# A change to a kernel

A Trainium2 kernel in raw Bass. Each change is traced through the code before it is run; then its result is given, and at the end why.

## The inputs

From the reference program:

~~~python
D_MODEL = 1024
BATCH = 1
SEQ = 1024
DEPTH = 1
D_MIX = D_MODEL
SSM_WIDTH = D_MIX // 2
SSM_GROUP = 16
SSM_GROUPS = SSM_WIDTH // SSM_GROUP
SSM_STATE = 64
MLA_HEADS = 4
QK_NOPE = 128
QK_ROPE = 64
QK_DIM = QK_NOPE + QK_ROPE
V_HEAD = 128
MLA_WIDTH = MLA_HEADS * V_HEAD
Q_LORA = 256
KV_LORA = 128
PLE_DIM = 256
ROPE_THETA = 10000.0
Q_BLOCK = 128
LN_EPS = 1e-5
RMS_EPS = 1e-6
DT_MIN = 1e-3
DT_MAX = 1e-1
MAX_POS_OFFSET = 4096
DEEPNORM_ALPHA = (2 * DEPTH) ** 0.25
DEEPNORM_BETA = (8 * DEPTH) ** -0.25
IN_SPLITS = (SSM_WIDTH, SSM_WIDTH, Q_LORA, KV_LORA, QK_ROPE, MLA_WIDTH)
D_IN = sum(IN_SPLITS)
IN_SPLIT_POINTS = tuple(int(v) for v in np.cumsum(IN_SPLITS)[:-1])
GRID_W = 64
HEAD_DIM = 64
N_HEADS_DIL = 8
N_HEADS_NA = 8
WIDTH_DIL = N_HEADS_DIL * HEAD_DIM
WIDTH_NA = N_HEADS_NA * HEAD_DIM
DIL_PATTERNS = ((128, 1), (512, 4), (2048, 16))
QUERY_BLOCK = 64
NA_ROWS_MAX = 8
NA_COLS = 16
T5_BUCKETS = 32
T5_MAX_DISTANCE = 1024
D_FF = 2816
CONV_WIDTH = 3
def setup_inputs(seed=0):
    out = dict(first_inputs(seed))
    for name, value in second_inputs(seed + 1).items():
        if name != "x":
            out[name + "_2"] = value
    return out
def setup_inputs(seed=0):
    import zlib
    import numpy as np
    out = dict(_drawn_inputs(seed))
    spreads = {}
    factors = {'a_re': 64.0,
     'a_im': 64.0,
     'log_dt': 64.0,
     'b_re': 64.0,
     'b_im': 64.0,
     'c_re': 64.0,
     'c_im': 64.0,
     'b_glu': 8.0,
     'q_norm_g': 8.0,
     'kv_norm_g': 8.0,
     'g_mix_2': 8.0,
     'g_ffn_2': 3.758,
     'conv_b_2': 8.0,
     'g_final_2': 2.704}
    for name, (base, spread) in spreads.items():
        noise = np.random.default_rng([zlib.crc32(name.encode()), seed]).standard_normal(out[name].shape)
        drawn = base * np.exp(spread * noise) if base else spread * noise
        out[name] = __import__('jax').numpy.asarray(drawn.astype(out[name].dtype))
    for name, factor in factors.items():
        out[name] = (out[name] * factor).astype(out[name].dtype)
    return out
~~~

## The kernel

This version passes the check below. Parts that the changes do not touch are left out, as marked.

~~~python
import math
from contextlib import ExitStack
import numpy as np
import concourse.bass as bass
from concourse import mybir
F32 = mybir.dt.float32
I32 = mybir.dt.int32
F32R = mybir.dt.float32r
ALU = mybir.AluOpType
ACT = mybir.ActivationFunctionType
P = 128
SEQ = 1024
D = 1024
FT = D // P
# ... lines 15 to 50 left out
def program(nc, t, out):
    with ExitStack() as ctx:
        sems = {}
        def S(name):
            name = ONE_COUNT.get(name, (name, 0))[0]
            if name not in sems:
                sems[name] = ctx.enter_context(nc.semaphore(name))
            return sems[name]
# ... lines 59 to 145 left out
        V_ROWS = {A: page(a, 4).rearrange("p (s d) -> p s d", s=8) for A, a in (("dil", 38), ("na", 28))}
# ... lines 147 to 225 left out
        BL = rounded_pages("branch_low", (28, 29, 30, 31, 16, 17, 18, 19), 8)
# ... lines 227 to 262 left out
        def attention_pe(pe, A, bufs, items, per_turn, turns, before):
            SBUF, PTB = bufs
            n, step, used = len(items), 0, 0
            for what in steps_of(items, per_turn, turns):
# ... lines 267 to 271 left out
                if isinstance(what, str):
# ... lines 273 to 277 left out
                    continue
# ... lines 279 to 309 left out
        def attention_dve(dve, A, bufs, items, per_turn, turns, scale, before):
            SBUF, PTB = bufs
            n, step, used = len(items), 0, 0
            for what in steps_of(items, per_turn, turns):
# ... lines 314 to 316 left out
                if isinstance(what, str):
# ... lines 318 to 323 left out
                    continue
# ... lines 325 to 410 left out
        def dl_pe(pe):
            for u in range(DL_UNITS + DL_OUT):
                if u < DL_UNITS:
                    hp, b = divmod(u, 8)
                    first = dl_window(b)[0]
# ... lines 416 to 420 left out
                    for i in range(2):
                        h = slice(64 * i, 64 * i + 64)
                        pe.matmul(ps[:, 2 * (u % 2) + i, 0:256], DQ[h, hp, b * P:(b + 1) * P],
                                  DK[h, hp, first:first + 256], start=True, stop=True)
# ... lines 425 to 504 left out
        def dl_act(act):
            for u in range(DL_UNITS + DL_OUT):
# ... lines 507 to 521 left out
                if o >= 0 and o % 4 == 3:
                    hp, half = divmod(o // 4, 2)
                    act.wait_ge(S("dil_out"), o + 1)
                    act.activation(OAT[:, hp, BANK * half:BANK * (half + 1)].rearrange("p (b j r) -> p b r j", b=4, r=4),
# ... lines 526 to 537 left out
        def na_unit(u):
            hp, m = divmod(u, 8)
            first = max(m - 1, 0)
            return hp, m, 8 * first, min(m + 2, 8) - first
# ... lines 542 to 619 left out
        def na_act(act, then):
            for u in range(NA_UNITS + OUT_LAG):
# ... lines 622 to 642 left out
                if o >= 0 and o % 4 == 3:
                    hp, half = divmod(o // 4, 2)
                    act.wait_ge(S("na_out"), o + 1)
                    act.activation(by_tile(ONT[:, hp, :])[:, 4 * half:4 * half + 4],
# ... lines 647 to 733 left out
        FINAL_TILES = [(k, 0) for k in range(4)] + [(k, 1) for k in (4, 5, 6, 7, 0, 1, 2, 3)] + [(k, 0) for k in range(4, 8)]
# ... lines 735 to 764 left out
        def final_add_dve(dve, q):
            h, first = FINAL_TILES[q][1], q in (1, 5)
            dve.wait_ge(S("norm_square"), squares_to("final", 0) + q + 1)
            y = half_of(TEMPS_4[2], h)
            if not first:
                dve.wait_ge(S("tile_added"), FINAL_ADDED + (q - 1 if q < 4 else q - 2))
            dve.tensor_tensor(y, FINAL_SQUARES[0] if first else y, FINAL_SQUARES[q % 4], ALU.add)\
# ... lines 772 to 1046 left out
        class Blocks:
            def __init__(self, base, first, order, tile0, sum0, dve, dve0, act, act0):
                self.base, self.first, self.order = base, first, order
                self.at = {x: i for i, x in enumerate(self.order)}
                self.tiles, self.sums, self.paired = tile0 + 2 * first, sum0, base == B_WOUT2
# ... lines 1052 to 1055 left out
            def summed(self, n, s):
                if self.paired:
                    return self.sums + 4 * (n // 2) + n % 2 + {3: 1, 2: 3}[s]
                return self.sums + 2 * (n - self.first) + {3: 1, 2: 2}[s]
            def all_done(self):
                return self.tiles + len(self.order)
        def in_turn(first, end):
            order = []
            for n in range(first, end):
                order += [(n, p) for p in (1, 6, 2, 7, 5, 4)]
                if n > first:
# ... lines 1067 to 1098 left out
        IN = Blocks(B_IN, 0, in_turn(0, N_PAIRS), 0, 0, in_dve, 0, in_act, 0)
# ... lines 1100 to 1113 left out
        def parts_before(X):
            return nth(X.base + 2 * X.first - 1) + 1
# ... lines 1116 to 1147 left out
        DOWN_AT = {x: i for i, x in enumerate(DOWN_STEPS)}
# ... lines 1149 to 1174 left out
        def down_split(s):
            if s < POOL_STEPS:
                return S("w_split"), nth(B_DOWN) + s + 1
# ... lines 1178 to 1189 left out
        def _(sp):
# ... lines 1191 to 1250 left out
            def slot_free(b):
# ... lines 1252 to 1254 left out
                if KINDS[o - B_WOUT] == "summed":
                    X = UP if o >= B_UP else OUT if o >= B_WOUT2 else IN
                    n, half = divmod(o - X.base, 2)
                    return "w_split", parts_before(X) + X.at[n, 4 if half else 3] + 1
                return ("w_split" if KINDS[o - B_WOUT] == "split" else "raw_used"), nth(o) + 1
            def stage(b0, per, its, srcs):
# ... lines 1261 to 1264 left out
                if its > 1:
                    kinds = KINDS[b0 - B_WOUT:b0 - B_WOUT + per]
                    more = {"w_split": kinds.count("split"), "raw_used": kinds.count("raw")}
# ... lines 1268 to 1317 left out
            def values_near(first, sets, token, landed):
                sp.dma_start(DV_NEAR[:, first:first + sets, :],
# ... lines 1320 to 1343 left out
            def na_bias(hp):
                for i in range(2):
                    for r in range(16):
                        first = min(max(r - 4, 0), 8)
                        src = bass.AP(t["rpb"].tensor, (15 * (2 * hp + i) + r - first) * P + 48, [[1, 8], [P, 8], [1, 24]])
                        sp.dma_start(NB[8 * r:8 * r + 8, hp % 2, i, 0, 8 - first:16 - first, :], src)\
# ... lines 1350 to 1375 left out
            sp.wait_ge(S("branch_tile"), 2)
# ... lines 1377 to 1420 left out
        def _(pool):
# ... lines 1422 to 1491 left out
            for half in range(2):
                pool.dma_start(page(46)[64 * half:64 * half + 64, :], KR[0:64, :]).then_inc(S("kr_landed"), 16)
                pool.dma_start(page(47)[64 * half:64 * half + 64, :], KR[64:128, :]).then_inc(S("kr_landed"), 16)
# ... lines 1495 to 1517 left out
            def first_low(j):
                b = B_WOUT + 2 * j
                pool.wait_ge(S("w_high"), j + 1)
                pool.tensor_tensor(w_parts_1(b)[1], ring[:, b % RING, :], w_parts_1(b)[0].bitcast(F32), ALU.subtract)\
                    .then_inc(S("w_split"), 1)
# ... lines 1523 to 1530 left out
            def split(b, i=0, per=0):
# ... lines 1532 to 1557 left out
                pool.tensor_tensor(low, raw, high.bitcast(F32), ALU.subtract).then_inc(S("w_split"), 1)
# ... lines 1559 to 1591 left out
            def branch_first(u):
# ... lines 1593 to 1603 left out
                if step % 4 == 3:
                    ins.then_inc(S("w_high" if step < 4 else "w_split"), 1)
            def split_sums(X, free):
                split0 = parts_before(X)
                for s, (n, p) in enumerate(X.order):
                    parts, src = block_parts(X, s), block_weights(X, n, p)
                    pool.wait_ge(S("w_high"), split0 + s + 1)
                    pool.tensor_tensor(parts[:, BANK:], src, parts[:, 0:BANK].bitcast(F32), ALU.subtract)\
                        .then_inc(S("w_split"), 1)
                    a11, a21, a22, s2 = (block_weights(X, n, x) for x in (1, 5, 4, 6))
                    if p == 1:
                        second = X.base + 2 * n + 1
                        pool.wait_ge(S(f"w_landed{second % RING}"), 16 * (second // RING + 1))
                        pool.wait_ge(S("w_split"), split0 + s + 1)
                        pool.tensor_tensor(a11, a11, a21, ALU.subtract).then_inc(S("block_sum"), 1)
                    if p == (2 if X is OUT else 1):
# ... lines 1620 to 1624 left out
                        else:
                            pool.wait_ge(S("block_dve"), X.dve["s4", n - 1] if n > X.first else free)
# ... lines 1627 to 1641 left out
            for s in range(POOL_STEPS):
                high = W_DOWN[s % 4]
                pool.wait_ge(S("w_high"), down_high_done(s))
                pool.tensor_tensor(half_of(high, 1), down_weights(*DOWN_STEPS[s]), half_of(high, 0).bitcast(F32), ALU.subtract)\
                    .then_inc(S("w_split"), 1)
        @block.scalar
        def _(act):
# ... lines 1649 to 1853 left out
            act.wait_ge(S("gains_made"), 1)
            for what in MIX_ACT:
                if what == "root":
                    root_mix()
                elif what == "dist":
                    distances()
                elif what == "copy":
                    act.wait_ge(S("norm_spread"), norms_to("rms_mix"))
                    act.activation(quarters(RSTD_MIX), ps[:, 0:4, 0:256], ACT.Copy).then_inc(S("norm_stat_read"), 1)
                else:
                    (biased if what[0] == "y" else mixed_high)(what[1])
            act.dma_start(x_spill, HV).then_inc(S("spilled"), 16)
            def values_out(A):
                for j in range(2):
                    act.wait_ge(S(f"{A}_v_tiles"), 2 * j + 2)
                    act.activation(V_ROWS[A][:, 2 * j:2 * j + 2, :], ps[:, 2 * j:2 * j + 2, :], ACT.Copy)\
                        .then_inc(S(f"{A}_v_act"), 1)
                act.wait_ge(S(f"{A}_v_act"), 2)
                act.wait_ge(S(f"{A}_v_dve"), 2)
                act.dma_start(values_dram[A == "na"].rearrange("(s p) d -> p s d", p=P), V_ROWS[A])\
                    .then_inc(S(f"{A}_v_in_dram"), 16)
            def part_high(X, s):
                n, p = X.order[s]
                if s >= 6:
                    act.wait_ge(S("tile_done"), X.tiles + s - 5)
                elif X is OUT:
                    act.wait_ge(S("branch_tile"), 7 if s < 2 else 8)
                elif X is IN and s < 2:
                    act.wait_ge(S("w_used"), B_WOUT + whole(B_V2 + 2) + 1)
                elif X is IN and s < 4:
                    act.wait_ge(S("na_v_tiles"), 8)
                elif X is IN:
                    act.wait_ge(S("h_split"), FT + 4)
                elif s >= 2:
                    act.wait_ge(S("tile_done"), X.tiles - (1 if s < 4 else 0))
                b = X.base + 2 * n + (p == 4)
                if p in (1, 2, 4):
                    act.wait_ge(S(f"w_landed{b % RING}"), 16 * (b // RING + 1))
                elif p in (6, 7):
                    act.wait_ge(S("block_sum"), X.summed(n, 3 if p == 7 else 2))
                else:
                    act.wait_ge(S("block_dve"), X.dve["s4" if p == 3 else "s1", n])
                act.activation(block_parts(X, s)[:, 0:BANK], block_weights(X, n, p), ACT.Copy).then_inc(S("w_high"), 1)
            def partial(X, n, p, dst, before):
                act.wait_ge(S("tile_done"), X.done(n, p))
                if before:
                    act.wait_ge(S("block_dve"), before)
                act.activation(dst, ps[:, up_bank(n), :], ACT.Copy, scale=in_scale(n) if X is IN else 1.0)\
                    .then_inc(S("block_act"), 1)
            def gate_t_high(i, last):
                act.wait_ge(S("block_dve"), IN.dve[f"t{i}", last])
                act.activation(TG_HIGH[i - 1], TG_SUM[i - 1], ACT.Copy).then_inc(S("h_high"), 1)
            def second_first(n):
                act.wait_ge(S("tile_done"), IN.done(n, 4))
                if n < N_PAIRS - 4:
                    act.wait_ge(S("gates_out"), 32 * n)
                elif n == N_PAIRS - 4:
                    act.wait_ge(S("na_v_in_dram"), 16)
                elif n == N_PAIRS - 2:
                    ada_read(32, N_LATE)
                dst, order = in_place(n, 1, 0)
                act.activation(dst, order(ps[:, up_bank(n), :]), ACT.Sigmoid if n < N_GATES else ACT.Copy, scale=in_scale(n))\
                    .then_inc(S("block_act"), 1)
            def sigmoid(x, ready):
                act.wait_ge(S("block_dve"), ready)
# ... lines 1919 to 1929 stand in the diff
            part_high(IN, 1)
# ... lines 1931 to 1937 stand in the diff
                n, p = IN.order[s - 1]
                if p == 1:
# ... lines 1940 to 1945 stand in the diff
                elif p == 7:
                    partial(IN, n, 7, U3_G, IN.dve["c22", n - 1] if n else None)
                elif p == 4:
                    second_first(n)
                if s + 5 < n_parts:
                    part_high(IN, s + 5)
                if p == 4 and n < N_GATES:
                    sigmoid(GT[:, 1, BANK:], IN.dve["c22", n])
                elif p == 3 and n < N_GATES:
                    sigmoid(GT[:, 0, :], IN.dve["c12", n])
            dl_act(act)
            na_act(act, lambda u: branch_high(u // 4 - 1) if u in (4, 8, 12, 16) else None)
            for k in range(4, FT):
                act.wait_ge(S("na_out_read"), 2 * (k - 3))
                branch_high(k)
            for k in range(4):
                act.wait_ge(S("gate_used"), k + 1)
                act.activation(HH[k][:, 0:BANK], MRG[:, k, 0:BANK], ACT.Copy).then_inc(S("h_high"), 1)
                act.wait_ge(S("block_dve"), OUT.dve["t1", k])
                act.activation(HH[k][:, BANK:], MRG[:, k, 0:BANK], ACT.Copy).then_inc(S("h_high"), 1)
            for k in range(4, 7):
                high(k, "gate_used", k + 1, MRG)
            act.wait_ge(S("w_split"), parts_before(OUT))
            part_high(OUT, 0)
            part_high(OUT, 1)
            act.wait_ge(S("branch_tile"), 8)
            part_high(OUT, 2)
            for i in range(2):
                act.dma_start(X3[:, 4 * i:4 * i + 4, :], x_spill[:, 4 * i:4 * i + 4, :]).then_inc(S("back"), 16)
            high(7, "gate_used", 8, MRG)
            for s in range(3, 6):
                part_high(OUT, s)
            act.wait_ge(S("block_dve"), OUT.dve["t4", 7])
            act.activation(OUT_T2, quarter(MRG, 1, 1), ACT.Copy).then_inc(S("h_high"), 1)
            act.activation(OUT_T3, quarter(MRG, 0, 1), ACT.Copy).then_inc(S("h_high"), 1)
            part_high(OUT, 6)
            act.activation(quarter(MRG_R, 0, 0), quarter(MRG, 1, 0), ACT.Copy).then_inc(S("h_high"), 1)
            act.wait_ge(S("gains_made"), 2)
            squares = 0
            for s in range(7, len(OUT.order)):
                part_high(OUT, s)
                if s >= 17 and squares < 4:
                    act.wait_ge(S("x3_ready"), squares + 1)
                    square_act(act, "rms_ffn", squares, lambda k: X3[:, OUT_TILES[k], :], TEMPS_5)
                    squares += 1
            for k in range(squares, FT):
                act.wait_ge(S("x3_ready"), k + 1)
                if k == FT - 2:
                    act.activation(stat[:, 0:1], eps[:, 0:1], ACT.Sqrt)
                square_act(act, "rms_ffn", k, lambda k: X3[:, OUT_TILES[k], :], TEMPS_5)
            act.dma_start(x_spill, X3).then_inc(S("spilled"), 16)
            root_act(act, "rms_ffn", TEMPS_5, 1)
            for k in range(FT):
                act.wait_ge(S("norm_scaled"), tiles_to("rms_ffn", k + 1))
                act.activation(HH[k], HV2[:, k, :], ACT.Identity, scale=gains[:, 8 + k:9 + k], bias=ada[:, 24 + k:25 + k])\
                    .then_inc(S("h_high"), 1)
            for k in range(FT):
                act.activation(HV2[:, k, :], HV2[:, k, :], ACT.Identity, scale=gains[:, 8 + k:9 + k],
                               bias=ada[:, 24 + k:25 + k]).then_inc(S("norm_ready"), 1)
            def down_high(s):
                p, j = DOWN_STEPS[s]
                if s < 4:
                    act.wait_ge(S("tile_done"), UP.tiles + len(UP.order) - 6 + s + 1)
                else:
                    act.wait_ge(S("down_used"), s - 3)
                if p in (1, 2, 4):
                    act.wait_ge(*down_landed(down_load(p, j)))
                else:
# ... lines 2014 to 2026 left out
            def centre(n, half, src):
                if n > 0:
                    act.wait_ge(S("ffn_ready"), n)
                act.activation(UPB[:, half, :], src, ACT.Identity, scale=one(conv, n + (2 + half) * N_UP),
                               bias=one(conv, n + (6 + half) * N_UP)).then_inc(S("block_act"), 1)
# ... lines 2032 to 2046 left out
            for half in range(2):
                act.wait_ge(S("tile_done"), UP_TILE + half + 1)
                centre(0, half, two(2 * half))
            t_high(2)
            act.wait_ge(S("spilled"), 32)
            act.wait_ge(S("w_split"), parts_before(UP))
            part_high(UP, 0)
            t_high(3)
            part_high(UP, 1)
            gelu(0)
            part_high(UP, 2)
            part_high(UP, 3)
            act.wait_ge(S("tile_done"), UP_TILE + 3)
            centre(1, 0, two(4))
            part_high(UP, 4)
            part_high(UP, 5)
            for s in range(1, len(UP.order) + 1):
# ... lines 2064 to 2070 left out
                elif p == 4:
                    partial(UP, n, 4, UPC[:, 1, 0:BANK], UP.dve["right_g", n - 1] if n > FIRST else None)
                    if s + 5 < len(UP.order):
                        part_high(UP, s + 5)
                    gate_centre(n)
                    continue
                if s + 5 < len(UP.order):
                    part_high(UP, s + 5)
# ... lines 2079 to 2128 left out
        def _(dve):
# ... lines 2130 to 2283 left out
            for half in range(2):
                if half:
                    skip()
                qs = slice(half * PAIRS // 2, (half + 1) * PAIRS // 2)
# ... lines 2288 to 2294 left out
                for q in range(PAIRS // 2):
                    at = half * PAIRS // 2 + q
# ... lines 2297 to 2301 left out
                dve.wait_ge(S("scanned"), PAIRS * (half + 1))
# ... lines 2303 to 2460 left out
                dve.tensor_tensor(HL[k], H4[:, k % 4, :], HH[k].bitcast(F32), ALU.subtract).then_inc(S("h_split"), 1)
            for what in MIX_DVE:
                if what == "mean":
                    mean_square()
                elif what == "rstd":
                    rstd_mix()
                else:
                    {"z": scaled, "m": mixed_norm, "l": low_mix}[what[0]](what[1])
            def low(base, src, ready=None, tiles=range(FT)):
                for k in tiles:
                    if ready:
                        ready(k)
                    dve.wait_ge(S("h_high"), base + k + 1)
                    dve.tensor_tensor(HL[k], src(k), HH[k].bitcast(F32), ALU.subtract)\
                        .then_inc(S("h_split"), 1)
            def values_out(A):
                for j in range(2, 4):
                    dve.wait_ge(S(f"{A}_v_tiles"), 2 * j + 2)
                    dve.tensor_copy(V_ROWS[A][:, 2 * j:2 * j + 2, :], ps[:, 2 * j:2 * j + 2, :]).then_inc(S(f"{A}_v_dve"), 1)
            def sum_1(X, n):
                a21, a22 = block_weights(X, n, 5), block_weights(X, n, 4)
                dve.wait_ge(S("block_sum"), X.summed(n, 3))
                dve.tensor_tensor(a21, a21, a22, ALU.add).then_inc(S("block_dve"), 1)
            def sum_4(X, n):
                a12, s2 = block_weights(X, n, 2), block_weights(X, n, 6)
                dve.wait_ge(S("w_split"), parts_before(X) + X.at[n, 2] + 1)
                dve.wait_ge(S("block_sum"), X.summed(n, 2))
                dve.tensor_tensor(a12, a12, s2, ALU.subtract).then_inc(S("block_dve"), 1)
            def c_sum(X, n, p, out_, t, part, given):
                dve.wait_ge(S("tile_done"), X.done(n, p))
                dve.wait_ge(S("block_act"), X.act[given, n])
                dve.tensor_tensor(out_[:, t * BANK:(t + 1) * BANK], ps[:, up_bank(n) + (1 if p == 2 else 2), :],
                                  part, ALU.add).then_inc(S("block_dve"), 1)
            def in_sum(n, p, i, t, part, given):
                dve.wait_ge(S("tile_done"), IN.done(n, p))
                dve.wait_ge(S("block_act"), IN.act[given, n])
                dst, order = in_place(n, i, t)
                x = order(ps[:, up_bank(n) + (1 if p == 2 else 2), :])
                if in_scale(n) == 1.0:
                    ins = dve.tensor_tensor(dst, x, order(part), ALU.add)
                else:
                    ins = dve.scalar_tensor_tensor(dst, x, in_scale(n), part, ALU.mult, ALU.add)
                ins.then_inc(S("block_dve"), 1)
            def late_sum(i):
                x = late_slot(i)
                rows = x.rearrange("p (k n) -> p k n", k=FT)
                dve.wait_ge(*T(f"late_landed{i % 4}", 16 * (i // 4 + 1)))
                tt(rows, rows, csilu[:].unsqueeze(2).to_broadcast((P, FT, P)), ALU.mult)
                for w in (512, 256):
                    tt(x[:, 0:w], x[:, 0:w], x[:, w:2 * w], ALU.add)
                dve.tensor_tensor(x[:, 0:P], x[:, 0:P], x[:, P:2 * P], ALU.add).then_inc(S("late_summed"), 1)
            def gate_t(i, x, terms):
                for j, (op, y) in enumerate(terms):
                    dve.tensor_tensor(TG_SUM[i - 1], x if j == 0 else TG_SUM[i - 1], y.bitcast(F32), op)\
                        .then_inc(S("block_dve"), 1)
                    dve.wait_ge(S("block_dve"), IN.dve[f"t{i}", j])
            def gate_t_low(at, i):
                dve.wait_ge(S("h_high"), FT + at)
                dve.tensor_tensor(TG_LOW[i - 1], TG_SUM[i - 1], TG_HIGH[i - 1].bitcast(F32), ALU.subtract)\
                    .then_inc(S("h_split"), 1)
            def branch_low(k):
                dve.wait_ge(S("h_high"), H_BRANCH + k + 1)
                dve.tensor_tensor(BL[k], OAT[:, k, :] if k < 4 else ONT[:, k - 4, :], BH[k].bitcast(F32),
                                  ALU.subtract).then_inc(S("h_split"), 1)
# ... lines 2525 to 2535 stand in the diff
            gate_t_low(3, 1)
            for i in range(4):
                late_sum(i)
            values_out("na")
            sum_1(IN, 0)
            sum_4(IN, 0)
            gate_t_low(4, 4)
            dve.wait_ge(S("dil_v_in_dram"), 16)
            in_sum(0, 2, 0, 0, P1_G, "p1")
            sum_1(IN, 1)
            in_sum(0, 5, 1, 1, U3_G, "u3")
            for n in range(1, N_PAIRS):
                sum_4(IN, n)
                in_sum(n - 1, 3, 0, 1, U2_G, "u2")
                if n < N_PAIRS - 4:
                    dve.wait_ge(S("gates_out"), 32 * n)
                elif n == N_PAIRS - 4:
                    dve.wait_ge(S("na_v_in_dram"), 16)
                elif n == N_PAIRS - 2:
                    dve.wait_ge(S("raw_used"), 16 + N_LATE)
                in_sum(n, 2, 0, 0, P1_G, "p1")
                if n + 1 < N_PAIRS:
                    sum_1(IN, n + 1)
                in_sum(n, 5, 1, 1, U3_G, "u3")
                if n < 13:
                    late_sum(n + 3)
# ... lines 2562 to 2573 stand in the diff
            def out_t(what, dst, a, b):
                dve.tensor_tensor(dst, a, b, ALU.subtract).then_inc(S("block_dve"), 1)
                dve.wait_ge(S("block_dve"), OUT.dve[what])
            def out_sum(n, p, what, tile, t):
                dve.wait_ge(S("tile_done"), OUT.done(n, p))
                first = {"b": "p1", "u3": "c22", "c12": "u2"}
                if what in first:
                    dve.wait_ge(S("block_dve"), OUT.dve[first[what], n])
                m, bank = 2 * n + tile, up_bank(n) + {1: 0, 6: 0, 7: 0, 4: 0, 2: 1, 5: 2, 3: 2}[p]
                x = X3[:, m, t * BANK:(t + 1) * BANK]
                dve.scalar_tensor_tensor(x, ps[:, bank, :], ada[:, 16 + m:17 + m], x, ALU.mult, ALU.add)\
                    .then_inc(S("block_dve"), 1)
                if what in ("c21", "c12"):
                    dve.wait_ge(S("block_dve"), OUT.dve[what, n])
                    dve.sem_inc(S("x3_ready"), 1)
            def merged(m):
                a, b, bank = MRG[:, m, :], GT[:, m % 2, :], 4 * (m % 2)
                dve.wait_ge(S(f"landed{m // 4}"), 32)
                dve.wait_ge(S(f"landed{2 + m % 2}"), 16 + 16 * (m // 2 + 1))
                dve.wait_ge(S("branch_tile"), m + 1)
                dve.tensor_tensor(a, a, two(bank), ALU.mult).then_inc(S("branch_read"), 1)
                dve.tensor_tensor(b, b, two(bank + 2), ALU.mult).then_inc(S("branch_read"), 1)
                dve.wait_ge(S("branch_read"), 2 * m + 2)
                dve.tensor_tensor(a, a, b, ALU.add).then_inc(S("gate_used"), 1)
            def quarter_t1_low(k):
                out_low(("t1", k), HL[k][:, BANK:], MRG[:, k, 0:BANK], HH[k][:, BANK:])
            def later_sums(k):
                b11, b12 = MRG[:, k - 4, 0:BANK], MRG[:, k - 4, BANK:]
                b21, b22 = MRG[:, k, 0:BANK], MRG[:, k, BANK:]
                out_t(("t3", k), b12, b22, b12)
                out_t(("t2", k), b22, b22, b11)
                out_t(("t4", k), b21, b21, b22)
            for k in range(4):
                merged(k)
                if k:
                    quarter_t1_low(k - 1)
                out_low(("b", k), HL[k][:, 0:BANK], MRG[:, k, 0:BANK], HH[k][:, 0:BANK])
                out_t(("t1", k), MRG[:, k, 0:BANK], MRG[:, k, BANK:], MRG[:, k, 0:BANK])
            for k in range(4, FT):
                if k == 7:
                    sum_1(OUT, 0)
                merged(k)
                if k == 7:
                    sum_1(OUT, 1)
                if k == 4:
                    quarter_t1_low(3)
                out_low(("b", k), HL[k], MRG[:, k, :], HH[k])
                later_sums(k)
            out_low(("t2", 0), quarter(MRG_R, 1, 1), quarter(MRG, 1, 1), OUT_T2)
            dve.wait_ge(S("back"), 32)
            out_sum(0, 1, "p1", 0, 0)
            out_sum(1, 1, "p1", 0, 0)
            out_low(("t3", 0), quarter(MRG_R, 0, 1), quarter(MRG, 0, 1), OUT_T3)
            out_sum(0, 6, "u2", 0, 1)
            out_low(("t4", 0), quarter(MRG_R, 1, 0), quarter(MRG, 1, 0), quarter(MRG_R, 0, 0))
            out_sum(1, 6, "u2", 0, 1)
            for n in (0, 1):
                out_sum(n, 5, "c22", 1, 1)
            for n in (0, 1):
                out_sum(n, 7, "u3", 1, 1)
                sum_4(OUT, n)
            for g in (0, 2):
                if g:
                    for n in (g, g + 1):
                        out_sum(n, 5, "c22", 1, 1)
# ... lines 2639 to 2668 left out
            def taps(n, half, src):
                y = UPB[:, half, :]
                dve.wait_ge(S("block_act"), centred_up(n, half))
                dve.scalar_tensor_tensor(y[:, 1:], src[:, :SEQ - 1], one(conv, n + (half * N_UP)), y[:, 1:],
                                         ALU.mult, ALU.add).then_inc(S("block_dve"), 1)
                dve.wait_ge(S("block_dve"), UP.dve["left_" + "vg"[half], n])
                dve.scalar_tensor_tensor(y[:, :SEQ - 1], src[:, 1:], one(conv, n + ((4 + half) * N_UP)),
# ... lines 2676 to 2745 left out
            for half in range(2):
                taps(0, half, two(2 * half))
# ... lines 2748 to 2802 left out
            for j in range(DOWN_PAIRS):
# ... lines 2804 to 2806 left out
                first, second = sorted(DOWN_AT[p, j] for p in (3, 7))
                down_low(first)
# ... lines 2809 to 2839 left out
        def _(pe):
# ... lines 2841 to 3095 left out
            def split_with_ada(base, a0, done, free, before, high, low, first, ready, columns):
                for m in range(first, 8):
                    n = nth(base + 2 * m)
                    pe.wait_ge(S("w_split"), n + 1)
# ... lines 3100 to 3105 left out
                    if base == B_WPG and m == FT - 1:
                        by_halves(2, *w_parts_1(base + 2 * m), high, low, "w_used", columns[m], done)
                        continue
# ... lines 3109 to 3113 left out
            for m in range(2):
                pe.wait_ge(S("w_split"), nth(B_WPG + 2 * m) + 1)
# ... lines 3116 to 3166 left out
            def values(A, base):
# ... lines 3168 to 3176 left out
                    return mm
                for b in range(4):
                    pe.wait_ge(S("w_split"), nth(base + b) + 1)
                    if A == "dil" and b == 0:
                        for k in range(2):
                            pe.wait_ge(S("norm_ready"), y_ready(k, "h"))
                            for t in range(8):
                                products_of(b, k, t, ((0, HH), (2, HH)))
                        for k in range(2):
                            pe.wait_ge(S("h_split"), k + 1)
                            for t in range(8):
                                products_of(b, k, t, ((0, HL),))
                        continue
                    for k in range(2):
                        if A == "dil":
                            pe.wait_ge(S("h_split"), 2 * b + k + 1)
                        for t in range(8):
                            if A == "na" and b == 0 and k == 0 and t % 2 == 0:
                                pe.wait_ge(S("dil_v_act" if t < 4 else "dil_v_dve"), t // 2 % 2 + 1)
                            mm = products_of(b, k, t, ((0, HH), (0, HL), (2, HH)))
                            if b == 3 and k == 1:
                                mm.then_inc(S(f"{A}_v_tiles"), 1)
            values("dil", B_V1)
            values("na", B_V2)
            def block_input(X, p, k):
                if p < 4:
                    t_ = slice(BANK, PAGE) if p == 3 else slice(0, BANK)
                    return [x[k if p == 1 else 4 + k][:, t_] for x in (HH, HL)]
                i = 3 if p == 4 else p - 5
                return [x[i][:, k, :] for x in ((T_HIGH, T_LOW) if X is UP else (TG_HIGH, TG_LOW))]
            def block_products(X, inputs, free):
                for s, (n, p) in enumerate(X.order):
                    pe.wait_ge(S("w_split"), parts_before(X) + s + 1)
                    if n == X.first and p >= 4:
                        pe.wait_ge(S("h_split"), inputs[p])
                    if p == 1:
                        if n < X.first + 2:
                            pe.wait_ge(*free[n - X.first])
                        else:
                            pe.wait_ge(S("block_act"), X.act["c21", n - 2])
                    elif p in (2, 5):
                        if n >= X.first + 2:
                            pe.wait_ge(S("block_dve"), X.dve["c11" if p == 2 else "c12", n - 2])
                    elif p == 3:
                        pe.wait_ge(S("block_dve"), X.dve["c22", n])
                    else:
                        pe.wait_ge(S("block_act"), X.act[{6: "p1", 7: "u2", 4: "u3"}[p], n])
                    o = ps[:, up_bank(n) + (1 if p == 2 else 2 if p in (3, 5) else 0), :]
                    parts = block_parts(X, s)
                    for k in range(4):
                        high, low = block_input(X, p, k)
                        for q, (at, x) in enumerate(((0, high), (0, low), (BANK, high))):
                            mm = pe.matmul(o, parts[:, at + k * P:at + (k + 1) * P], x,
                                           start=p in (1, 2, 5) and k == 0 and q == 0, stop=k == 3 and q == 2,
                                           skip_group_check=True)
                            if X is IN and s == 0 and k == 0 and q == 0:
                                mm.then_inc(S("w_used"), 1)
                    mm.then_inc(S("tile_done"), 1)
                    if X is IN and p == 7:
                        for i in late_columns(n):
                            pe.wait_ge(S("late_summed"), i + 1)
                            pe.matmul(ps[:, 3, i:i + 1], late_slot(i)[:, 0:P], ones[:, 0:1], start=True, stop=True)\
                                .then_inc(S("raw_used"), 1)
            block_products(IN, {7: FT + 1, 6: FT + 2, 5: FT + 3, 4: FT + 4},
                           ((S("na_v_act"), 2), (S("na_v_dve"), 2)))
# ... lines 3242 to 3260 stand in the diff
                        for nt in range(2):
                            mm = pe.matmul(ps[:, bank + k // 4 * 2 + nt, :], high_low[w_][:, k * P:(k + 1) * P],
                                           x_[k][:, nt * BANK:(nt + 1) * BANK],
# ... lines 3264 to 3270 stand in the diff
            def out_input(p, k):
                if p < 4:
                    t_ = slice(BANK, PAGE) if p == 3 else slice(0, BANK)
                    return [x[k if p == 1 else 4 + k][:, t_] for x in (HH, HL)]
                if p == 5:
                    return HH[k][:, BANK:], HL[k][:, BANK:]
                if p == 4:
                    return MRG_R[:, k, 0:BANK], MRG_R[:, 4 + k, 0:BANK]
                return (OUT_T2[:, k, :], MRG_R[:, 4 + k, BANK:]) if p == 6 else (OUT_T3[:, k, :], MRG_R[:, k, BANK:])
            for s, (n, p) in enumerate(OUT.order):
                pe.wait_ge(S("w_split"), parts_before(OUT) + s + 1)
                given = {6: ("p1", n), 7: ("u2", n), 4: ("u3", n), 3: ("c22", n),
                         1: ("c21", n - 2), 2: ("b", n - 2), 5: ("c12", n - 2)}[p]
                if given[1] >= 0:
                    pe.wait_ge(S("block_dve"), OUT.dve[given])
                o = ps[:, up_bank(n) + {1: 0, 6: 0, 7: 0, 4: 0, 2: 1, 5: 2, 3: 2}[p], :]
                parts = block_parts(OUT, s)
                if n == 1 and p == 1:
                    pe.wait_ge(S("branch_read"), 16)
                for k in range(4):
                    if n == 0:
                        part = {1: ("b", k), 2: ("b", 4 + k), 3: ("b", 4 + k), 5: ("t1", k),
                                6: ("t2", 0), 7: ("t3", 0), 4: ("t4", 0)}[p]
                        pe.wait_ge(S("h_split"), OUT_PART[part])
                    high, low = out_input(p, k)
                    for q, (at, x) in enumerate(((0, high), (0, low), (BANK, high))):
                        mm = pe.matmul(o, parts[:, at + k * P:at + (k + 1) * P], x,
                                       start=p in (1, 2, 5) and k == 0 and q == 0, stop=k == 3 and q == 2,
                                       skip_group_check=True)
                mm.then_inc(S("tile_done"), 1)
            pe.wait_ge(S("x3_ready"), 5)
            sum_pe(pe, "rms_ffn", TEMPS_5)
            def up_first():
                for m in range(2):
                    pe.wait_ge(S("w_split"), nth(B_UP + m) + 1)
                    for k in range(FT):
                        pe.wait_ge(S("h_high"), H_FFN + k + 1)
                        for i, w_ in enumerate(w_parts_up(m)):
                            for nt in range(2):
                                mm = pe.matmul(ps[:, 2 * m + nt, :], w_[:, k * P:(k + 1) * P],
                                               HH[k][:, nt * BANK:(nt + 1) * BANK], start=k == 0 and i == 0, stop=False)
                    mm.then_inc(S("up_low_used"), 1)
                for k in range(FT):
                    pe.wait_ge(S("h_split"), H_FFN + k + 1)
                    for m in range(2):
                        for nt in range(2):
                            mm = pe.matmul(ps[:, 2 * m + nt, :], w_parts_up(m)[0][:, k * P:(k + 1) * P],
                                           HL[k][:, nt * BANK:(nt + 1) * BANK], start=False, stop=k == FT - 1)
                            if k == FT - 1 and m and nt == 0:
                                mm.then_inc(S("w_used"), 1)
                        if k == FT - 1:
                            mm.then_inc(S("tile_done"), 1)
                pe.wait_ge(S("norm_scaled"), tiles_to("rms_ffn", FT))
            up_first()
            for half in range(2):
                n = nth(B_UP + 2 + half)
                pe.wait_ge(S("w_split"), n + 1)
                products(4 + 2 * half, *w_parts_up(2 + half), HH, HL, "w_used").then_inc(S("tile_done"), 1)
            block_products(UP, {5: H_UP + 1, 6: H_UP + 2, 7: H_UP + 3, 4: H_UP + 4},
                           tuple((S("block_dve"), UP.dve["right_g", i]) for i in range(2)))
            def down(s, m):
                p = DOWN_STEPS[s][0]
                weights, x = W_DOWN[s % 4], A_DOWN[s % 4]
                for q, (w_, x_) in enumerate(((0, 0), (0, 1), (1, 0))):
# ... lines 3335 to 3366 left out
def kernel(**inputs):
# ... lines 3368 to 3424 left out
    times = sum(((a % dil == 0) & (a <= win // 2)).astype(int) for win, dil in ((128, 1), (512, 4), (2048, 16)))
# ... lines 3426 to 3456 left out
~~~

## The check

Each version is built for the chip and then run in the instruction-level simulator with its race detector on. The run must end, and the outputs must be finite and agree with the reference within bounds. A version can fail by a data race, a semaphore race, a deadlock, NaN or inf, wrong values, a read of memory that it has not written, or a refusal by the build. The simulator fills memory that was never written with NaN and refuses most reads of bytes that still belong to an earlier tile.

## Change 1, to the kernel above

~~~diff
--- before.py
+++ after.py
@@ -1919,11 +1919,11 @@
                 act.activation(x, x, ACT.Sigmoid).then_inc(S("block_act"), 1)
             def branch_high(k):
                 act.activation(BH[k], OAT[:, k, :] if k < 4 else ONT[:, k - 4, :], ACT.Copy).then_inc(S("h_high"), 1)
+            gate_t_high(3, 2)
             act.wait_ge(S("spilled"), 16)
             act.wait_ge(S("dist_in_dram"), 16)
-            gate_t_high(3, 2)
+            values_out("dil")
             gate_t_high(2, 1)
-            values_out("dil")
             gate_t_high(1, 1)
             act.wait_ge(S("w_split"), parts_before(IN))
             part_high(IN, 0)
@@ -1931,7 +1931,6 @@
             values_out("na")
             part_high(IN, 2)
             part_high(IN, 3)
-            gate_t_high(4, 1)
             act.wait_ge(S("dil_v_in_dram"), 16)
             n_parts = len(IN.order)
             for s in range(1, n_parts + 1):
@@ -1940,6 +1939,7 @@
                     partial(IN, n, 1, P1_G, IN.dve["c11", n - 1] if n else None)
                     if n == 0:
                         part_high(IN, 4)
+                        gate_t_high(4, 1)
                         part_high(IN, 5)
                 elif p == 6:
                     partial(IN, n, 6, U2_G, IN.dve["c12", n - 1] if n else None)
@@ -2525,11 +2525,11 @@
             sub, add = ALU.subtract, ALU.add
             high_, low_ = ({(k, t_): quarter(x, k, t_) for k in range(2) for t_ in range(2)} for x in H_ALL)
             dve.wait_ge(S("h_split"), FT)
+            gate_t(3, high_[1, 1].bitcast(F32), ((sub, high_[0, 1]), (add, low_[1, 1]), (sub, low_[0, 1])))
+            values_out("dil")
             dve.wait_ge(S("spilled"), 16)
-            gate_t(3, high_[1, 1].bitcast(F32), ((sub, high_[0, 1]), (add, low_[1, 1]), (sub, low_[0, 1])))
             gate_t(2, TG_SUM[2], ((add, high_[0, 0]), (add, low_[0, 0])))
             gate_t_low(1, 3)
-            values_out("dil")
             gate_t(1, high_[1, 1].bitcast(F32), ((sub, TG_SUM[1]), (add, low_[1, 1])))
             gate_t(4, high_[1, 0].bitcast(F32), ((sub, TG_SUM[1]), (add, low_[1, 0])))
             gate_t_low(2, 2)
@@ -2562,12 +2562,12 @@
             in_sum(N_PAIRS - 1, 3, 0, 1, U2_G, "u2")
             dl_dve(dve)
             na_dve(dve, lambda u: branch_low(u // 4 - 1) if u in (7, 11, 15, 19) else None)
+            for k in range(4, FT):
+                branch_low(k)
             dve.wait_ge(S("ada_read"), 4)
             tt(ada[:, 32:48], ada_raw[:, 32:48], VV("b_ada")[:, 32:48], ALU.add)
             link(dve.scalar_tensor_tensor(gains[:, 8:16], ada[:, 32:40], 1.0, VV("g_ffn"), ALU.add, ALU.mult))
             dve.sem_inc(S("gains_made"), 1)
-            for k in range(4, FT):
-                branch_low(k)
             def out_low(what, dst, src, high):
                 dve.wait_ge(S("h_high"), OUT_PART[what])
                 dve.tensor_tensor(dst, src, high.bitcast(F32), ALU.subtract).then_inc(S("h_split"), 1)
@@ -3242,19 +3242,21 @@
             pe.wait_ge(S("ada_read"), 4)
             dl_pe(pe)
             na_pe(pe)
-            for m in range(8):
+            for m, half in [(0, 0), (1, 0), (0, 1), (1, 1)] + [(m, half) for m in range(2, 8) for half in range(2)]:
                 n, bank = nth(B_BRANCH + m), 4 * (m % 2)
-                pe.wait_ge(S("w_split"), n + 1)
                 high_low = BRANCH_FIRST[2 * m:2 * m + 2] if m < 2 else (WR[n % 2], WR[n % 2 + 2])
-                if m >= 2:
+                if half == 0:
+                    pe.wait_ge(S("w_split"), n + 1)
+                if m >= 2 and half == 0:
                     pe.wait_ge(S("branch_read"), 2 * m - 2)
-                elif m == 0:
+                elif m == 0 and half == 0:
                     pe.wait_ge(S("na_scores_read"), 2 * NA_UNITS)
-                else:
+                elif m == 1 and half == 0:
                     pe.wait_ge(S("na_pt_act"), NA_UNITS)
                     pe.wait_ge(S("na_pt_dve"), NA_UNITS)
+                elif m == 1:
                     pe.wait_ge(S("na_out_read"), 8)
-                for k in range(FT):
+                for k in range(4 * half, 4 * half + 4):
                     if m == 0:
                         pe.wait_ge(S("h_split"), H_BRANCH + k + 1)
                     for q, (w_, x_) in enumerate(((0, BH), (0, BL), (1, BH))):
@@ -3264,7 +3266,8 @@
                                            start=k % 4 == 0 and q == 0, stop=k % 4 == 3 and q == 2)
                             if m and k == 0 and q == 0 and nt == 0:
                                 mm.then_inc(S("w_used"), 1)
-                mm.then_inc(S("branch_tile"), 1)
+                if half:
+                    mm.then_inc(S("branch_tile"), 1)
             pe.wait_ge(S("branch_tile"), 8)
             pe.sem_inc(S("w_used"), 1)
             pe.wait_ge(S("branch_read"), 14)
~~~

### Trace

1. Hunks in order.
 - ACT, first hunk: `gate_t_high(3, 2)` goes ahead of the waits on `spilled` and `dist_in_dram`; `values_out("dil")` goes ahead of `gate_t_high(2, 1)`. Touches TG_HIGH[2], V_ROWS dil (pages 38 to 41), `h_high`, `dil_v_act`, `dil_v_in_dram`.
 - ACT, second and third hunks: `gate_t_high(4, 1)` leaves its place before the loop and goes inside it, at p == 1, n == 0, between `part_high(IN, 4)` and `part_high(IN, 5)`. Touches TG_HIGH[3], `h_high`, and its order against `w_high`.
 - DVE, first hunk: `gate_t(3, ...)` and `values_out("dil")` go ahead of `dve.wait_ge(S("spilled"), 16)`. Touches TG_SUM[2], V_ROWS dil, `block_dve`, `dil_v_dve`.
 - DVE, second hunk: `branch_low(4..7)` goes ahead of the `ada_read` wait and the gains. Touches BL[4..7], `h_split`, `gains_made`.
 - PE hunks: the branch products of m = 0 and 1 are interleaved by halves, with the waits divided between halves. Touches PSUM banks 0 to 7, `w_used`, `branch_tile`.

2. ACT, first hunk: can the new order of counts go wrong? The `h_high` order of the gates is still 3, 2, 1, so FT+1, FT+2, FT+3 mean what they did. `gate_t_high(3, 2)` waits for `IN.dve["t3", 2]`, which the DVE raises in `gate_t(3)`, still its first gate. `values_out("dil")` on ACT waits for `dil_v_dve` at 2. The DVE reaches that after only `gate_t(3)` and its own `values_out`, which waits for `dil_v_tiles` 6 and 8. PE needs `h_split` up to 2·3+1+1 = 8 for those tiles, which `dve.wait_ge(S("h_split"), FT)` shows to be complete already. No cycle arises here.

3. Same hunk and DVE, first hunk: do the accesses moved ahead of `spilled` overwrite HV while `act.dma_start(x_spill, HV)` still reads it? On ACT only TG_HIGH[2] moves ahead. On DVE, TG_SUM[2] and rows 4 to 7 of V_ROWS dil move ahead; the latter are pages 40 and 41, since `page(38, 4)` holds eight rows of 512. The pages of HV, TG_SUM and TG_HIGH are in left-out lines, so an overlap can be neither shown nor excluded. This remains an open possibility of a race.

4. `gate_t_high(4, 1)`, producer side. It waits for `IN.dve["t4", 1]`, then runs `.then_inc(S("h_high"), 1)`. Before it `h_high` has eight increments of the mixed tiles and three of gates 3, 2, 1, so 11. Its own increment makes 12 = FT+4. The DVE consumer is `gate_t_low(4, 4)`, which runs `dve.wait_ge(S("h_high"), FT + at)` with at = 4, so 12, and then raises `h_split`. The gate lows are called as (1,3), (2,2), (3,1), (4,4), so `h_split` goes 8 → 9, 10, 11, and only the fourth makes 12. PE's table `{7: FT + 1, 6: FT + 2, 5: FT + 3, 4: FT + 4}` agrees with this count.

5. The same call, neighbours on ACT. The question is whether anything ahead of the new place waits for what follows it. Traced for the first trip:
 - `part_high(IN, 0)` and `part_high(IN, 1)` take the branch `X is IN and s < 2`; `part_high(IN, 2)` and `part_high(IN, 3)` take `s < 4` and wait for `na_v_tiles` at 8.
 - s = 1 in the loop gives `IN.order[0]` = (0, 1), so p == 1. `partial(IN, 0, 1, P1_G, None)` waits for the first IN tile. PE makes this without any gate input, because only `p >= 4` waits for `inputs[p]`. So ACT passes it.
 - `part_high(IN, 4)`: s = 4 fails `s >= 6`, `X is OUT`, `s < 2` and `s < 4`, and falls to `elif X is IN: act.wait_ge(S("h_split"), FT + 4)`.
 That wait needs 12 in `h_split`. By step 4 the twelfth comes from `gate_t_low(4, 4)`, which needs `h_high` at 12, which comes from `gate_t_high(4, 1)`, the next instruction on ACT.

6. Could another increment break the cycle? Other raises of `h_high` on ACT are `branch_high`, the HH, OUT_T2, OUT_T3 and MRG_R copies, the later norm tiles and `t_high`. All come after the loop, so behind the blocked wait. Pool's `branch_first` raises `w_high` or `w_split`, not `h_high`. Other raises of `h_split` on DVE (`branch_low`, `out_low`, `low`, `t_low`) come after `gate_t_low(4, 4)` in its program. DVE stops there: between gate low 3 and gate low 4 it has `late_sum`, `values_out("na")`, `sum_1` and `sum_4`, none of which raise `h_split`. Each engine has its own instruction stream and synchronises only through semaphores, as the Trainium skill's architecture page states, so ACT cannot go past its own wait to issue the later activation. The cycle holds on every schedule: ACT waits for `h_split` 12, and DVE waits for `h_high` 12, which ACT has not issued. In the earlier version the gate preceded the loop, so the wait was satisfiable.

7. What do the other engines do meanwhile? PE may use parts 0 to 3, whose highs were issued, and then waits for `w_split` of part 4, which needs its `w_high`. Pool's `split_sums` waits for `w_high` of the same part. Neither can feed ACT or DVE the missing count. Everything downstream stops.

8. DVE, second hunk: `branch_low(4..7)` needs `h_high` of `branch_high(4..7)`, which ACT issues after `na_out_read` at 2(k-3), without waiting for `gains_made`. ACT waits for `gains_made` at 2 only much later, before `squares = 0`. The order of `h_split` stays 4, 5, 6, 7, and the ada writes are delayed, not advanced. Closes.

9. PE hunk: order (0,0), (1,0), (0,1), (1,1). Bank is `4 * (m % 2) + k // 4 * 2 + nt`: banks 0,1, then 4,5, then 2,3, then 6,7. No bank is shared between open groups, and each group runs its own k % 4 from start to stop. m = 1 has no `h_split` wait, but half 0 of m = 0 has waited for H_BRANCH+4 before half 0 of m = 1, and half 1 of m = 0 for H_BRANCH+8 before half 1 of m = 1. `w_split` is waited for at half 0 of each. `branch_tile` is raised only at half 1, in order m = 0, 1, 2..7. `na_out_read` at 8 now guards only half 1 of m = 1. Whether that suits banks 4 and 5 depends on the left-out bank use of the na part, where scores, PT and outputs are placed. It is open, but far later than step 5.

10. Ranking. The cycle of step 5 is certain and rests wholly on printed lines. The races of steps 3 and 9 are only possible; step 3's would be met earlier in the run if the pages overlapped, while step 9's place is never reached. The expected result is a hang: ACT at `part_high(IN, 4)`, DVE at `gate_t_low(4, 4)`.

Verdict before the run: it deadlocks (chance of passing: 2 in 100).

### Result

The version deadlocked.

~~~text
DeadlockException: Deadlock detected!
simulate(): machine quiescent with 44 timeline(s) still parked — deadlock:
  core 0 I-13416: parked on SemWait { wait: SyncWait { sync_type: semaphore, id: 123, ant_name: Some("block_act"), wait_mode: sem_ge_imm, wait_value: Some(2), wait_reg: None }, receive_overhead_ns: 29 }
  core 0 I-1567: parked on SemWait { wait: SyncWait { sync_type: semaphore, id: 172, ant_name: Some("w_high"), wait_mode: sem_ge_imm, wait_value: Some(29), wait_reg: None 
~~~

## Trying a fix

Step 5 found this cycle. In the cut message, `w_high` 29 is likely Pool's `split_sums` waiting for part 4; `block_act` 2, on another line, is likely PE's p == 7 waiting for `u2`. `gate_t_high(4, 1)` must precede `part_high(IN, 4)` and can stay inside the loop.

~~~diff
--- before.py
+++ after.py
@@ -1939,6 +1939,6 @@
                     partial(IN, n, 1, P1_G, IN.dve["c11", n - 1] if n else None)
                     if n == 0:
+                        gate_t_high(4, 1)
                         part_high(IN, 4)
-                        gate_t_high(4, 1)
                         part_high(IN, 5)
                 elif p == 6:
~~~

The gate's own wait, `IN.dve["t4", 1]`, is met before DVE reaches `gate_t_low(4, 4)`, so `h_high` and then `h_split` reach 12. No count or order of increments changes. What remains is what the deadlock may have hidden: the early halves of the branch products, the `w_used` raised by (1, 0) before (0, 1), and bank reuse after `na_out_read`. These rest on left-out lines and keep some doubt. Chance of passing: 79 in 100.

The patched version passed the check.

The run confirms that the swap cures the deadlock, and that the whole change with it passes in the simulator; the patched version was not run on a chip. It adds no wait and takes back no hunk: `gate_t_high(4, 1)` still follows the first partial. It gives up only the gate's place behind `part_high(IN, 4)`. The other hunks passed together, none tested alone. The readings of `w_high` and `block_act` rest partly on left-out lines. The cut message does not show the two deciding waits, `h_split` and `h_high` at 12; the swap, which changes nothing else, bears them out. The try's "No count or order of increments changes" holds only within each semaphore: on ACT the gate's `h_high` increment now precedes the `w_high` increment of part 4.

## Why change 1 failed

The deciding rule comes from the code and from how the engines synchronise: on an engine that runs its stream in order, a wait must not precede the increment that it depends on, even through another engine. Before the change `gate_t_high(4, 1)` stood ahead of the loop, and so ahead of the wait for `FT + 4` in `part_high`. A chip would hang too: the Trainium skill's page on debugging hangs lists unsatisfiable semaphore waits as a cause.

The trace in hindsight. Step 5, closed by step 6, decided it. Step 7 is too generous in "PE may use parts 0 to 3, whose highs were issued, and then waits for `w_split` of part 4". Part 3 is (0, 7), and PE waits there for `X.act` of "u2", the second `block_act`, so it finishes only parts 0 to 2. Step 5 calls the gate "the next instruction on ACT"; it is the next call, since the second wait and the Copy of `part_high(IN, 4)` come first. Step 10's "rests wholly on printed lines" is too strong: the eight `h_high` increments of the mixed tiles are raised in left-out lines, and the printed waits for `FT + at` only agree with them. Steps 3 and 9 rested on left-out page and bank assignments. The patched version keeps the hunks of both steps unchanged, so the simulator met no race there; for a chip this is not run.

To carry over. When a call that raises a semaphore is moved later on an in-order engine, check every wait it now stands behind, through the other engines, for a need of that same increment; here `part_high(IN, 4)` hid such a wait in a branch on `s`.
